# A change to a kernel

A Trainium2 kernel in raw Bass. Each change is traced through the code before it is run; then its result is given, and at the end why.

## The inputs

From the reference program:

~~~python
D_MODEL = 1024
BATCH = 1
SEQ = 512
DEPTH = 1
HEAD_DIM = 128
GDN_HEADS = 4
GDN_QK = GDN_HEADS * HEAD_DIM
GDN_V = GDN_HEADS * HEAD_DIM
GDN_CONV = 4
GDN_CHUNK = 64
NSA_HEADS = 4
NSA_KV_GROUPS = 1
NSA_HPG = NSA_HEADS // NSA_KV_GROUPS
NSA_Q = NSA_HEADS * HEAD_DIM
NSA_KV = NSA_KV_GROUPS * HEAD_DIM
CMP_LEN = 32
CMP_STRIDE = 16
SLC_BLOCK = 64
SLC_TOPK = 16
WINDOW = 512
NSA_Q_BLOCK = 64
FORCE_SCORE = 1.0e4
MEM_LEN = 256
XA_HEADS = 4
XA_HEAD_DIM = D_MODEL // XA_HEADS
D_FF = ((8 * D_MODEL // 3 + 255) // 256) * 256
ROPE_THETA = 10000.0
LN_EPS = 1e-5
RMS_EPS = 1e-6
NEG = -1.0e30
ATTN_SCALE = HEAD_DIM ** -0.5
DN_ALPHA = (2 * DEPTH) ** 0.25
DN_BETA = (8 * DEPTH) ** -0.25
IN_SPLITS = (3 * GDN_QK, GDN_V, GDN_HEADS, GDN_HEADS, NSA_Q, 6 * NSA_KV, 3 * NSA_HEADS, D_MODEL, D_MODEL)
N_IN = sum(IN_SPLITS)
kernel_name = "hybrid_gdn_nsa_deepnorm_block"
~~~

The reference program's inputs, by name, type and shape:

~~~text
x: float32 [1, 512, 1024]
mem: float32 [1, 256, 1024]
positions: int32 [1, 512]
w_in: float32 [1, 1024, 5396]
gdn_conv_w: float32 [1, 4, 1536]
gdn_a_log: float32 [1, 4]
gdn_dt_bias: float32 [1, 4]
gdn_norm_w: float32 [1, 128]
cmp_pos_k: float32 [1, 32, 128]
cmp_pos_v: float32 [1, 32, 128]
cmp_k_w1: float32 [1, 4096, 128]
cmp_k_w2: float32 [1, 128, 128]
cmp_v_w1: float32 [1, 4096, 128]
cmp_v_w2: float32 [1, 128, 128]
w_up_gdn: float32 [1, 512, 1024]
w_up_nsa: float32 [1, 512, 1024]
w_mix_out: float32 [1, 1024, 1024]
ln1_g: float32 [1, 1024]
ln1_b: float32 [1, 1024]
xa_wq: float32 [1, 1024, 1024]
xa_wk: float32 [1, 1024, 1024]
xa_wv: float32 [1, 1024, 1024]
xa_wo: float32 [1, 1024, 1024]
ln2_g: float32 [1, 1024]
ln2_b: float32 [1, 1024]
ffn_w_gate: float32 [1, 1024, 2816]
ffn_w_up: float32 [1, 1024, 2816]
ffn_w_down: float32 [1, 2816, 1024]
ln3_g: float32 [1, 1024]
ln3_b: float32 [1, 1024]
~~~

## The kernel

This version passes the check below. Parts that the changes do not touch are left out, as marked.

~~~python
from contextlib import ExitStack
import concourse.bass as bass
from concourse import mybir
F32 = mybir.dt.float32
F32R = mybir.dt.float32r
I32 = mybir.dt.int32
ALU = mybir.AluOpType
ACT = mybir.ActivationFunctionType
AX_X = mybir.AxisListType.X
P = 128
NEG = -1.0e30
LN_EPS, RMS_EPS = 1e-5, 1e-6
GDN_CONV = 4
CMP_LEN, CMP_STRIDE = 32, 16
C_LEVEL, C_IDENT, C_UPPER, C_ONES, C_CAUSAL, C_CMPADD, C_CMPVALID, C_COLS = 0, 7, 8, 9, 10, 11, 12, 13
# ... lines 16 to 20 left out
class Chunk:
    def __init__(self, first, i=0, stride=0):
        self.first, self.i, self.stride = first, i, stride
    def plus(self, k):
        return Chunk(self.first + k, self.i, self.stride)
    @property
    def slot(self):
        return self.first % 2
    def count(self, extra=0):
        return self.first + extra + self.stride * self.i if self.stride else self.first + extra
    def used(self, extra=0):
        return self.count(extra + 1)
    def slot_loads(self):
        n = 16 * (self.first // 2 + 1)
        return n + 16 * (self.stride // 2) * self.i if self.stride else n
class Chain:
    def __init__(self, eng, sem):
        self.eng, self.sem, self.base, self.n = eng, sem, 0, 0
# ... lines 39 to 52 left out
def build(nc, x, mem, positions, w_in, gdn_conv_w, gdn_a_log, gdn_dt_bias, gdn_norm_w, cmp_pos_k, cmp_pos_v,
          cmp_k_w1, cmp_k_w2, cmp_v_w1, cmp_v_w2, w_up_gdn, w_up_nsa, w_mix_out, ln1_g, ln1_b,
          xa_wq, xa_wk, xa_wv, xa_wo, ln2_g, ln2_b, ffn_w_gate, ffn_w_up, ffn_w_down, ln3_g, ln3_b, table, out):
    S, D = x.shape[1], x.shape[2]
    ML = mem.shape[1]
    KD = D // P
    R = S // P
# ... lines 60 to 63 left out
    FF = ffn_w_gate.shape[2]
    KF = FF // P
# ... lines 66 to 74 left out
    CH_XK, CH_XV, CH_XQ, CH_XO, CH_FF, CH_DOWN, CH_END = 33, 37, 41, 45, 49, 71, 82
# ... lines 76 to 78 left out
    with ctx:
        def sem(name):
            return ctx.enter_context(nc.semaphore(name))
# ... lines 82 to 86 left out
        def fixed(name, shape, dt=F32):
# ... lines 88 to 94 left out
        vecT = fixed("vecT", [P, 113])
# ... lines 96 to 100 left out
        whi = fixed("whi", [P, 2, 2048], F32R)
        wlo = fixed("wlo", [P, 2, 2048], F32R)
        xh = fixed("xh", [P, KD, S], F32R)
        xl = fixed("xl", [P, KD, S], F32R)
        RB = (o[0] + 31) // 32 * 32
        def reg(name, shape, at_kb, dt=F32):
            return sb(name, shape, dt, RB + int(at_kb * KB))
# ... lines 108 to 110 left out
        xnat = reg("xnat", [P, R, D], 96)
        vec = reg("vec", [113, P], 0)
# ... lines 113 to 137 left out
        rms_t = reg("rms_t", [P, H, S], 16)
        oah = reg("oah", [P, H, S], 0, F32R)
# ... lines 140 to 145 stand in the diff
        kcmpT = reg("kcmpT", [P, 32], 114.25)
        kcmp_t = reg("kcmp_t", [P, 2, 32], 114.375)
# ... lines 148 to 155 left out
        yh = reg("yh", [P, KD, S], 24, F32R)
        yl = reg("yl", [P, KD, S], 40, F32R)
# ... lines 158 to 170 stand in the diff
        assert RB + int(114.75 * KB) + base <= nc.sbuf_usable_end, RB + 114.75 * KB + base - nc.sbuf_usable_end
        def sm(a, n):
# ... lines 173 to 180 left out
        ident = cst[:, C_IDENT * P:(C_IDENT + 1) * P]
        upper = cst[:, C_UPPER * P:(C_UPPER + 1) * P]
        ones = cst[:, C_ONES * P:(C_ONES + 1) * P]
        causal = cst[:, C_CAUSAL * P:(C_CAUSAL + 1) * P]
# ... lines 185 to 192 left out
        pb = [banks_all[:, n, :] for n in range(8)]
        w_loaded = [sem("w_loaded0"), sem("w_loaded1")]
# ... lines 195 to 201 stand in the diff
                return
            act.wait_ge(w_loaded[n.slot], n.slot_loads())
            if n.first >= 2 or n.stride:
                act.wait_ge(w_used, n.used(-1))
            act.activation(whi[:, n.slot], wraw[:, n.slot], ACT.Copy).then_inc(w_hi, 1)
        def act_skip(act, chunks):
            act.sem_inc(w_hi, chunks)
        def pool_skip(pool, n):
            pool.wait_ge(w_used, n.used(1))
            pool.sem_inc(w_lo, 1)
        def pool_split(pool, n):
            pool.wait_ge(w_hi, n.count(1))
            pool.tensor_tensor(wlo[:, n.slot], wraw[:, n.slot], whi[:, n.slot].bitcast(F32),
                              ALU.subtract).then_inc(w_lo, 1)
        def load_chunk(sp, n, src, k, cols):
            if n.first >= 2 or n.stride:
                sp.wait_ge(w_lo, n.count(-1))
                if n.stride:
                    sp.sem_inc(loads_issued, 1)
            sp.dma_start(wraw[:, n.slot, 0:k * cols].rearrange("p (k c) -> p k c", k=k), src)\
              .then_inc(w_loaded[n.slot], 16)
        def rows(w):
            return w[0].rearrange("(k p) c -> p k c", p=P)
        def passes(ps, wt, xt, first, last):
            nc.tensor.matmul(ps, wt[1], xt[0], start=first, stop=False)
            nc.tensor.matmul(ps, wt[0], xt[1], start=False, stop=False)
            return nc.tensor.matmul(ps, wt[0], xt[0], start=False, stop=last)
        def pe_chunk_T(pe, n, act_h, act_l, kt, tiles, banks, n_tok, wait_bank):
            cols = tiles * P
            wh = whi[:, n.slot, 0:kt * cols].rearrange("p (k c) -> p k c", k=kt)
            wl = wlo[:, n.slot, 0:kt * cols].rearrange("p (k c) -> p k c", k=kt)
            pe.wait_ge(w_lo, n.count(1))
            for m in range(tiles):
                wait_bank(m)
                for k in range(kt):
                    c = slice(m * P, (m + 1) * P)
# ... lines 238 to 256 stand in the diff
        def pe_chunk_pair(pe, n, act_h, act_l, k0, kt, banks, first, between=None):
            for s, r in STAGGERED:
                m = n.plus(s)
                if r == 0:
                    pe.wait_ge(w_lo, m.count(1))
                if between:
                    between(s, r)
                wh = whi[:, m.slot].rearrange("p (k c) -> p k c", k=kt)
                wl = wlo[:, m.slot].rearrange("p (k c) -> p k c", k=kt)
                t = slice(r * P, (r + 1) * P)
                for i, bank in enumerate(banks):
                    c = slice(i * 512, (i + 1) * 512)
                    for k in range(kt):
                        a = k0 + s * kt + k
                        last = passes(pb[bank + r][:, :], (act_h[:, a, t], act_l[:, a, t]), (wh[:, k, c], wl[:, k, c]),
                                      first and s == 0 and k == 0, s == 1 and k == kt - 1)
                    if r == R - 1 and i == len(banks) - 1:
                        last.then_inc(w_used, 1)
                    elif s == 1:
                        last.then_inc(tile_ready, 1)
        turn = {k: (sem(f"turned_{k}"), sem(f"turned_hi_{k}"), sem(f"turned_lo_{k}")) for k in ("x", "mem", "x1", "x2")}
        def pe_turn(pe, key, src, nr, steps=range(KD), bank0=4):
            ps_ready, hi_done, lo_done = turn[key]
            g = R // nr
            for s in steps:
                if s >= 4:
                    pe.wait_ge(lo_done, s - 3)
                for k in range(g * s, g * s + g):
                    for r in range(nr):
                        c = (k % g * nr + r) * P
                        last = nc.tensor.transpose(pb[bank0 + s % 4][:, c:c + P], src[:, r, k * P:(k + 1) * P], ident)
                last.then_inc(ps_ready, 1)
        def turned(s, nt, bank0):
            return pb[bank0 + s % 4].rearrange("p (k t) -> p k t", t=nt)
        def act_turn(act, key, dst, nt, steps=range(KD), bank0=4):
            ps_ready, hi_done, lo_done = turn[key]
            g = S // nt
            for s in steps:
                act.wait_ge(ps_ready, s + 1)
                act.activation(dst[:, g * s:g * s + g, :], turned(s, nt, bank0), ACT.Copy).then_inc(hi_done, 1)
        def dve_turn(dve, key, hi, dst, nt, steps=range(KD), bank0=4):
            ps_ready, hi_done, lo_done = turn[key]
            g = S // nt
            for s in steps:
                dve.wait_ge(hi_done, s + 1)
                k = slice(g * s, g * s + g)
                dve.tensor_tensor(dst[:, k, :], turned(s, nt, bank0), hi[:, k, :].bitcast(F32), ALU.subtract)\
                   .then_inc(lo_done, 1)
        def pe_turn_row(pe, key, src, r):
            for a in range(2):
                for k in range(4):
                    c = (4 * a + k) * P
                    last = nc.tensor.transpose(pb[4 * (1 - a) + r][:, k * P:(k + 1) * P], src[:, r, c:c + P], ident)
                last.then_inc(turn[key][0], 1)
        def turned_row(a, r):
            return pb[4 * (1 - a) + r].rearrange("p (k t) -> p k t", t=P)
        def act_turn_row(act, key, dst, r):
            for a in range(2):
                act.wait_ge(turn[key][0], 2 * r + a + 1)
                act.activation(dst[:, 4 * a:4 * a + 4, r * P:(r + 1) * P], turned_row(a, r), ACT.Copy).then_inc(turn[key][1], 1)
        def dve_turn_row(dve, key, hi, dst, r):
            for a in range(2):
                dve.wait_ge(turn[key][1], 2 * r + a + 1)
                v = (slice(None), slice(4 * a, 4 * a + 4), slice(r * P, (r + 1) * P))
                dve.tensor_tensor(dst[v], turned_row(a, r), hi[v].bitcast(F32), ALU.subtract).then_inc(turn[key][2], 1)
        vec_ps, vec_done = sem("vec_ps"), sem("vec_done")
# ... lines 323 to 337 left out
        v_ps, v_done, o_ps, o_done, st_ps, st_done = (sem(k) for k in ("v_ps", "v_done", "o_ps", "o_done", "st_ps", "st_done"))
        oln_done = sem("oln_done")
# ... lines 340 to 345 stand in the diff
        y_done = sem("y_done")
        xn_loaded, mem_loaded = sem("xn_loaded"), sem("mem_loaded")
        lnp_loaded = {k: sem(f"lnp{k}_loaded") for k in (1, 2, 3)}
        ln_sum = {k: sem(f"ln{k}_sum") for k in (1, 2, 3)}
# ... lines 350 to 355 stand in the diff
            def __init__(self, name, groups, parts, width, key_tiles, scale, probs, probs_T, st):
                self.parts = parts
# ... lines 358 to 362 left out
        xat = Attention("xat", XH // 2, 4, lambda t: ML, lambda t: MR, XD ** -0.5, pxnat, pxT, xstats[:, :, :])
        def pe_attention(pe, at, scores, values, between=None, lag=2):
# ... lines 365 to 388 left out
        def act_attention(act, at, finish):
            for s in range(at.n + 6):
# ... lines 391 to 401 left out
                if 0 <= t < at.n:
# ... lines 403 to 407 left out
                    act.activation(at.probs_T[g % 2][:, :, 0:k, q * P:(q + 1) * P],
                                   banks_all[:, 2:4, 0:k * P].rearrange("p b (k q) -> p b k q", k=k),
                                   ACT.Copy).then_inc(at.t_done, 1)
# ... lines 411 to 440 left out
        x_rows = x.rearrange("a (r p) d -> p (a r) d", p=P)
        @block.sync
# ... lines 443 to 451 stand in the diff
                if steps // 2 > 1:
                    with sp.Fori(0, steps // 2) as i:
                        for j in range(2):
                            load_chunk(sp, Chunk(n0 + j, i, 2), src(i, j), k, cols)
                    rest = range(steps // 2 * 2, steps)
                else:
# ... lines 458 to 465 stand in the diff
            loads(CH_NSA, 5, lambda i, j: win[:, :, at(COL_QN + i * 512 + j * 256, 256)], KD, 256)
            for s in range(4):
                w1 = (cmp_k_w1, cmp_v_w1)[s // 2][0].rearrange("(l d) c -> d l c", d=P)
                load_chunk(sp, Chunk(CH_CMP + s), w1[:, 16 * (s % 2):16 * (s % 2) + 16, :], 16, P)
            upa, upb = rows(w_up_gdn), rows(w_up_nsa)
            with sp.Fori(0, 2) as i:
                c = Chunk(CH_COMB, i, 6)
                for g, (col, up) in enumerate(((COL_GATE + D, upb), (COL_GATE, upa))):
                    for j in range(2):
                        load_chunk(sp, c.plus(3 * g + j), win[:, :, at(col + i * 512 + j * 256, 256)], KD, 256)
                    load_chunk(sp, c.plus(3 * g + 2), up[:, :, at(i * 512, 512)], H, 512)
            sp.wait_ge(nsa.used, H)
            sp.dma_start(xnat[:, :, :], x_rows).then_inc(xn_loaded, 16)
            sp.wait_ge(oa_done, H)
            sp.dma_start(memnat[:, :, :], mem.rearrange("a (r p) d -> p (a r) d", p=P)).then_inc(mem_loaded, 16)
            def nat(w):
                w = rows(w)
                return lambda i, j: w[:, 4 * j:4 * j + 4, at(i * 512, 512)]
            def chan(w):
                w = rows(w)
# ... lines 486 to 493 left out
            wd = rows(ffn_w_down)
            for s in range(11):
                load_chunk(sp, Chunk(CH_DOWN + s), wd[:, 2 * s:2 * s + 2, :], 2, 1024)
            for r in range(R):
                sp.wait_ge(ln_done[3], r + 1)
                sp.dma_start(out_rows[:, r, :], xnat[:, r, :]).then_inc(out_stored, 16)
            sp.wait_ge(out_stored, 16 * R)
        @block.gpsimd
        def _(pool):
            with pool.Fori(0, CH_CMP // 2) as i:
# ... lines 504 to 514 left out
            with pool.Fori(0, (CH_END - n0) // 2) as i:
                for j in range(2):
                    pool_split(pool, Chunk(n0 + j, i, 2))
        @block.tensor
# ... lines 519 to 535 stand in the diff
            for j in range(2):
                if j:
                    pe.wait_ge(abg_tcopied, 1)
                    for c in range(R):
                        last = nc.tensor.transpose(pb[5][:, c * 20:(c + 1) * 20], abgT[:, c * P:(c + 1) * P],
                                                   ident[0:20, 0:20])
                    last.then_inc(abg_ps, 1)
                pe_chunk_T(pe, Chunk(CH_Z + j), xh, xl, KD, 2, (2 * j, 2 * j + 1), S,
                           lambda m, j=j: pe.wait_ge(conv_raw, 12 + 2 * j + m + 1))
            pe.wait_ge(cst_loaded, 32)
            with pe.Fori(0, 2) as i:
                for j in range(2):
                    pe_chunk_T(pe, Chunk(CH_NSA + j, i, 2), xh, xl, KD, 2, (2 * j, 2 * j + 1), S,
# ... lines 549 to 555 left out
            pe_chunk_T(pe, Chunk(CH_NSA + 4), xh, xl, KD, 2, (0, 1), S,
# ... lines 557 to 566 left out
            for s in range(4):
                n = Chunk(CH_CMP + s)
                a, half = s // 2, s % 2
                pe.wait_ge(w_loaded[n.slot], n.slot_loads())
# ... lines 571 to 575 left out
                last.then_inc(w_used, 1)
# ... lines 577 to 589 left out
            nc.tensor.matmul(pb[7][0:N_CMP, 384:384 + P], hcmp[:, 1, 0:N_CMP], w2v[:, :], start=True, stop=True).then_inc(kc_ps, 1)
# ... lines 591 to 681 left out
            for c in range(R):
# ... lines 683 to 691 left out
                if c < 2:
                    for k in range(R):
                        last = nc.tensor.transpose(pb[6 + c][:, k * P:(k + 1) * P], nsaT[:, 7 + 2 * c, k * P:(k + 1) * P], ident)
# ... lines 695 to 715 left out
                    last.then_inc(st_ps, 1)
                for h in range(H):
# ... lines 718 to 723 stand in the diff
                if s == 2:
                    for t in (2, 3):
# ... lines 726 to 731 left out
                    for h in range(H):
                        nc.tensor.matmul(pb[4 + h][:, :], ones, rms_t[:, h, :], start=True, stop=True).then_inc(osq_ps, 1)
# ... lines 734 to 740 stand in the diff
                    return
                if h >= 2:
# ... lines 743 to 753 left out
            with pe.Fori(0, 2) as i:
                for g, (ah, al) in enumerate(((obh, obl), (oah, oal))):
                    c = Chunk(CH_COMB + 3 * g, i, 6)
                    for j in range(2):
                        pe_chunk_T(pe, c.plus(j), xh, xl, KD, 2, (2 * j, 2 * j + 1), S,
# ... lines 759 to 763 left out
            for s in range(4):
                if s < 2:
                    pe.wait_ge(y_done, 4 + 4 * (s + 1))
                if s == 3:
                    pe.wait_ge(ln_sum[1], R)
                    pe.wait_ge(mem_loaded, 16)
                    pe_turn(pe, "mem", memnat, MR, range(4), bank0=0)
                pe_chunk_nat(pe, Chunk(CH_MIX + s), yh, yl, 4 * (s % 2), 4, R, 4 * (s // 2), s % 2 == 0, s % 2 == 1)
            pe.wait_ge(turn["mem"][2], 4)
            with pe.Fori(0, 2) as i:
                for j in range(2):
                    pe_chunk_T(pe, Chunk(CH_XK + j, i, 2), mh, ml, KD, 2, (2 * j, 2 * j + 1), ML,
                               lambda m, j=j: pe.wait_ge(km_done, 4 * i + 2 * j + m + 1))
            pe.wait_ge(km_done, 12)
            pe.wait_ge(ln_done[1], R)
            pe_turn(pe, "x1", xnat, R, range(0, 4))
            for s in range(4):
                pe_chunk_nat(pe, Chunk(CH_XV + s), mh, ml, 4 * (s % 2), 4, MR, 2 * (s // 2), s % 2 == 0, s % 2 == 1)
                if s == 0:
                    pe_turn(pe, "x1", xnat, R, range(4, KD))
            pe.wait_ge(vm_done, 4)
            pe.wait_ge(turn["x1"][2], KD)
            with pe.Fori(0, 2) as i:
                for j in range(2):
                    pe_chunk_T(pe, Chunk(CH_XQ + j, i, 2), xh, xl, KD, 2, (2 * j, 2 * j + 1), S,
                               lambda m, j=j: pe.wait_ge(q_done, 4 * i + 2 * j + m + 1))
            pe.wait_ge(q_done, 12)
# ... lines 791 to 798 stand in the diff
                for d in range(2):
                    if h:
# ... lines 801 to 807 left out
            for s in range(2):
                pe.wait_ge(ox_lo, XH * (s + 1))
                pe_chunk_nat(pe, Chunk(CH_XO + s), xh, xl, 4 * s, 4, R, 4, s == 0, s == 1)
            pe.wait_ge(xat.t_done, xat.n)
            def turn_x2(s, r):
                if (s, r) in ((0, 3), (1, 3)):
                    t = s
                    pe.wait_ge(ln_done[2], t + 1)
                    pe_turn_row(pe, "x2", xnat, t)
            pe_chunk_pair(pe, Chunk(CH_XO + 2), xh, xl, 0, 4, (0,), True, turn_x2)
            for r in (2, 3):
                pe.wait_ge(ln_done[2], r + 1)
                pe_turn_row(pe, "x2", xnat, r)
            pe.wait_ge(turn["x2"][2], KD)
            with pe.Fori(0, KF // 2) as i:
                pe_chunk_T(pe, Chunk(CH_FF, i, 2), xh, xl, KD, 2, (0, 1), S,
# ... lines 824 to 833 stand in the diff
            act.sem_inc(conv_raw, 4)
            cw = gdn_conv_w[0].rearrange("i (t c) -> (i t) c", c=P)
            nv = GDN_CONV * 3 * H
            win = rows(w_in)
            act.dma_start(posi[:, :], positions[0].partition_broadcast(P)).then_inc(pos_loaded, 16)
            act.dma_start(vec[0:nv, :], cw).then_inc(vec_loaded, 16)
            act.dma_start(vec[nv:nv + 32, :], cmp_pos_k[0]).then_inc(vec_loaded, 16)
            act.dma_start(vec[nv + 32:nv + 64, :], cmp_pos_v[0]).then_inc(vec_loaded, 16)
            act.dma_start(vec[nv + 64:nv + 65, :], gdn_norm_w).then_inc(vec_loaded, 16)
            act.dma_start(alog, gdn_a_log[0].partition_broadcast(P)).then_inc(par_loaded, 16)
            act.dma_start(dtb, gdn_dt_bias[0].partition_broadcast(P)).then_inc(par_loaded, 16)
            act.dma_start(w2k[:, :], cmp_k_w2[0]).then_inc(w2_loaded, 16)
            act.dma_start(w2v[:, :], cmp_v_w2[0]).then_inc(w2_loaded, 16)
# ... lines 847 to 857 stand in the diff
            act.activation(sinX[:, :], rope_t[0][:, :], ACT.Sin).then_inc(rope_act, 1)
            act.wait_ge(abg_loaded, 32)
            act.activation(abg_h[:, :, :], abg_raw[:, :, :], ACT.Copy).then_inc(abg_hi, 1)
            def tile_done(n, m, tiles, ready):
                if m == tiles - 1:
                    act.wait_ge(w_used, n.used(1))
                else:
                    act.wait_ge(tile_ready, ready + m + 1)
            with act.Fori(0, 3) as i:
                for j in range(2):
                    n = Chunk(CH_CONV + j, i, 2)
                    for m in range(2):
                        tile_done(n, m, 2, TR_CONV + 2 * i + j)
                        act.wait_ge(conv_done, 4 * i + 2 * j + m + 1)
                        act.activation(pads[:, 2 * j + m, 16:16 + S], pb[2 * j + m][:, :], ACT.Copy).then_inc(conv_raw, 1)
                    act_split(act, n.plus(2))
            act.wait_ge(abg_t, 1)
            act.activation(abgT[:, :], pb[4][0:20, :], ACT.Copy).then_inc(abg_tcopied, 1)
# ... lines 876 to 921 left out
            for m in range(2):
                tile_done(n, m, 2, TR_NSA + 4)
                act.activation(nsaT[:, 8 + m, :], pb[m][:, :], ACT.Copy).then_inc(nsa_copied, 1)
            act_skip(act, 4)
            act.wait_ge(w_used, Chunk(CH_CMP + 3).used(1))
            act.activation(hcmp_nat[0:N_CMP, :, :], pb[7][0:N_CMP, 0:2 * P].rearrange("p (n c) -> p n c", n=2),
                           ACT.Silu).then_inc(hn_done, 1)
            for h in range(H):
                act.wait_ge(kv_ps, H + h + 1)
                act.activation(vnat[:, h, :], pb[4 + h][:, :], ACT.Copy).then_inc(vn_done, 1)
                if h == 0:
                    act.wait_ge(hc_ps, 1)
                    act.activation(hcmp[:, :, 0:N_CMP], pb[7][:, 256:320].rearrange("p (n c) -> p n c", n=2)[:, :, 0:N_CMP],
                                   ACT.Copy).then_inc(hc_done, 1)
                if h >= 2:
                    act_split(act, Chunk(CH_COMB + h - 2))
            for h in range(H):
# ... lines 939 to 942 left out
                if h:
                    act.wait_ge(dmin_done, h)
# ... lines 945 to 950 stand in the diff
            with act.Fori(0, 5) as i:
                for h in range(H):
                    act.wait_ge(y_ps, 4 * i + h + 5)
                    act.activation(Yinv[:, h, :], pb[h][:, :], ACT.Copy).then_inc(yi_done, 1)
            for h in range(H):
                act.wait_ge(wt_ps, h + 1)
                act.activation(wTneg[:, h, :], pb[4 + h][:, :], ACT.Copy, scale=-1.0).then_inc(wt_done, 1)
            def turned_probs(t, bank):
                act.wait_ge(ct_ps, t + 1)
                act.activation(pcT[:, :, t * P:(t + 1) * P], bank[0:32, :].rearrange("p (h q) -> p h q", h=H),
                               ACT.Copy).then_inc(ct_done, 1)
            for c in range(R):
                t = slice(c * P, (c + 1) * P)
                if c < 2:
                    act.wait_ge(vs_ps, c + 1)
                    act.activation(nsaT[:, 7 + 2 * c, :], pb[6 + c][:, :], ACT.Copy).then_inc(vs_done, 1)
# ... lines 967 to 969 left out
                act.activation(oT[:, :, t], pb[1].rearrange("p (h t) -> p h t", h=H), ACT.Copy).then_inc(o_done, 1)
# ... lines 971 to 976 left out
            def nsa_hi(h, part):
                if part == 0:
                    act.wait_ge(nsa.used, h + 1)
                    act.activation(obh[:, h, :], pb[h % 2][:, :], ACT.Copy).then_inc(act_freed, 1)
# ... lines 981 to 986 left out
            with act.Fori(0, 2) as i:
# ... lines 988 to 997 left out
            def norm_params(k, g, b):
                act.dma_start(lnp[k][:, 0, :], g[0].partition_broadcast(P)).then_inc(lnp_loaded[k], 16)
# ... lines 1000 to 1006 stand in the diff
                act_split(act, Chunk(CH_MIX + s + 2))
# ... lines 1008 to 1010 left out
            act.sem_inc(km_done, 4)
            for s in range(4):
                std(1, s)
# ... lines 1014 to 1020 stand in the diff
                n = Chunk(CH_XV + s)
                if s % 2:
                    for m in range(MR):
                        tile_done(n, m, MR, TR_XV + s // 2)
                        act.activation(vm[:, m, (s // 2) * 512:(s // 2 + 1) * 512], pb[2 * (s // 2) + m][:, :],
                                       ACT.Copy).then_inc(vm_done, 1)
                act_split(act, n.plus(2))
                if s == 0:
                    act_turn(act, "x1", xh, S, range(4, KD))
            act.sem_inc(q_done, 4)
            with act.Fori(0, 2) as i:
                for j in range(2):
# ... lines 1033 to 1040 stand in the diff
                for d in range(2):
# ... lines 1042 to 1047 stand in the diff
            std(2, 1)
            act_turn_row(act, "x2", xh, 0)
            act_split(act, Chunk(CH_FF))
            act_turn_row(act, "x2", xh, 1)
            std(2, 2)
            std(2, 3)
            act_turn_row(act, "x2", xh, 2)
            act_split(act, Chunk(CH_FF + 1))
            act_turn_row(act, "x2", xh, 3)
            act.sem_inc(ff_silu, 2)
            with act.Fori(0, KF // 2) as i:
                for m in range(2):
                    tile_done(Chunk(CH_FF, i, 2), m, 2, TR_FF + 2 * i)
                    act.wait_ge(ff_done, 2 * i + m + 1)
# ... lines 1062 to 1064 left out
            for s in range(9):
                act_split(act, Chunk(CH_DOWN + s + 2))
# ... lines 1067 to 1069 left out
        def _(dve):
            ch = Chain(dve, dve_chain)
# ... lines 1072 to 1078 stand in the diff
            ch.link(dve.tensor_copy(r3, posi[:, :]))
            ch.link(dve.tensor_scalar(r0, r3, invf, None, ALU.mult))
            ch.link(dve.tensor_scalar(r1, r0, 1.0 / TWO_PI, ROUND, ALU.mult, ALU.add))
            ch.link(dve.tensor_scalar(r1, r1, ROUND, None, ALU.subtract))
# ... lines 1083 to 1092 left out
            dve.tensor_tensor(abg_l[:, :, :], abg_raw[:, :, :], abg_h[:, :, :].bitcast(F32), ALU.subtract).then_inc(abg_lo, 1)
            def tile_done(n, m, tiles, ready):
                if m == tiles - 1:
                    dve.wait_ge(w_used, n.used(1))
                else:
                    dve.wait_ge(tile_ready, ready + m + 1)
            dve.wait_ge(vec_done, 1)
            with dve.Fori(0, 3) as i:
# ... lines 1101 to 1121 left out
            dve.tensor_tensor(s_x.rearrange("p (c h) -> p c h", h=H), abg_v[:, :, 0:4],
                              dtb.unsqueeze(1).to_broadcast([P, R, H]), ALU.add).then_inc(scal_dve, 1)
# ... lines 1124 to 1147 left out
            dve.tensor_tensor(etail, gcgl[:, 16:32], gcgl[:, 0:16], ALU.subtract).then_inc(gc_done, 1)
# ... lines 1149 to 1176 left out
            dve.wait_ge(kc_ps, 1)
# ... lines 1178 to 1203 left out
            for h in range(H):
# ... lines 1205 to 1207 left out
                dve.tensor_tensor(units(Xinv[:, h, :]), ident.unsqueeze(1).to_broadcast([P, R, P]),
                                  units(Zinv[:, h, :]), ALU.subtract).then_inc(xi_done, 1)
            for h in range(H):
                dve.tensor_tensor(decay[:, h, :], pb[4 + h][:, :], decay[:, h, :], ALU.mult).then_inc(attn_done, 1)
            with dve.Fori(0, 5) as i:
# ... lines 1213 to 1215 left out
                for h in range(H):
                    dve.wait_ge(x_ps, 4 * i + h + 1)
                    dve.tensor_tensor(Xinv[:, h, :], Xinv[:, h, :], pb[4 + h][:, :], ALU.subtract).then_inc(xi_done, 1)
# ... lines 1219 to 1221 left out
            for h in range(H):
                dve.wait_ge(x_ps, 4 * 5 + h + 1)
                dve.tensor_tensor(Yinv[:, h, :], Yinv[:, h, :], pb[4 + h][:, :], ALU.subtract).then_inc(yi_done, 1)
            def cmp_scores(t):
# ... lines 1226 to 1231 left out
                dve.tensor_tensor(pv, pv, ma.unsqueeze(2).to_broadcast([P, H, N_CMP]), ALU.subtract).then_inc(cs_sub, 1)
# ... lines 1233 to 1269 left out
            def nsa_lo(h, part):
# ... lines 1271 to 1273 left out
                dve.tensor_tensor(obl[:, h, :], pb[h % 2][:, :], obh[:, h, :].bitcast(F32), ALU.subtract).then_inc(dve_freed, 1)
# ... lines 1275 to 1279 left out
            for h in range(H):
# ... lines 1281 to 1285 left out
                dve.tensor_tensor(oal[:, h, :], oT[:, h, :], oah[:, h, :].bitcast(F32), ALU.subtract).then_inc(oa_done, 1)
            dve.sem_inc(y_done, 4)
            with dve.Fori(0, 2) as i:
                ch.loop(i, 4 * 2)
                for g in range(2):
                    n = Chunk(CH_COMB + 3 * g + 2, i, 6)
                    for m in range(4):
# ... lines 1293 to 1297 left out
                        else:
# ... lines 1299 to 1304 left out
                            dve.tensor_tensor(yl[:, t, :], merge[:, m:m + 1, :], yh[:, t, :].bitcast(F32),
                                              ALU.subtract).then_inc(y_done, 1)
            ch.end_loop(2)
            def norm(k, tile, bank, halves, after_half=lambda: None, beside_std=lambda r: None):
                st = lnst.rearrange("p (r a b) -> p r a b", a=2, b=6)
                sums = [0]
                def total(hf, r):
                    idx, nn = tile(hf, r)
                    if idx is None:
                        dve.wait_ge(w_used, Chunk(nn).used())
                    else:
                        dve.wait_ge(tile_ready, idx)
                    c = slice(hf * 512, (hf + 1) * 512)
                    dve.scalar_tensor_tensor(out=xnat[:, r, c], in0=xnat[:, r, c], scalar=ALPHA,
                                             in1=pb[bank(hf) + r][:, :], op0=ALU.mult, op1=ALU.add).then_inc(ln_sum[k], 1)
                    sums[0] += 1
                    dve.wait_ge(ln_sum[k], sums[0])
                    ch.do(dve.bn_stats(st[:, r, hf, :], xnat[:, r, c]))
                if halves:
                    for r in range(R):
                        total(0, r)
                    after_half()
                for r in range(R):
                    for hf in range(1 if halves else 0, 2):
                        total(hf, r)
                    ch.wait()
                    dve.bn_aggr(lnag[:, 2 * r:2 * r + 2], lnst[:, 12 * r:12 * r + 12]).then_inc(ln_var[k], 1)
                    beside_std(r)
                    if r == 0:
                        dve.wait_ge(lnp_loaded[k], 32)
                    dve.wait_ge(ln_var[k], r + 1)
                    dve.wait_ge(ln_std[k], r + 1)
                    v = xnat[:, r, :]
                    ch.do(dve.reciprocal(lnrs[:, r:r + 1], lnsd[:, r:r + 1]))
                    ch.link(dve.scalar_tensor_tensor(out=v, in0=v, scalar=lnag[:, 2 * r:2 * r + 1], in1=lnp[k][:, 0, :],
                                                     op0=ALU.subtract, op1=ALU.mult))
                    dve.scalar_tensor_tensor(out=v, in0=v, scalar=lnrs[:, r:r + 1], in1=lnp[k][:, 1, :],
                                             op0=ALU.mult, op1=ALU.add).then_inc(ln_done[k], 1)
# ... lines 1343 to 1351 stand in the diff
                    dve.wait_ge(ox_hi, 2 * h + d + 1)
                    dve.tensor_tensor(xl[:, 2 * h + d, :], pb[d][:, :], xh[:, 2 * h + d, :].bitcast(F32),
                                      ALU.subtract).then_inc(ox_lo, 1)
            dve_attention(dve, ch, xat, lambda g, t: None, x_lo)
            norm(2, proj_order(TR_XO, CH_XO), lambda hf: 4 * (1 - hf), True,
                 beside_std=lambda r: dve_turn_row(dve, "x2", xh, xl, r - 1) if r else None)
            dve_turn_row(dve, "x2", xh, xl, R - 1)
            dve.wait_ge(turn["x2"][2], KD)
            dve.sem_inc(ff_done, 2)
            with dve.Fori(0, KF // 2) as i:
                ch.loop(i, 2 * 2)
                for m in range(2):
# ... lines 1364 to 1366 left out
                    t = bass.ds(2 * i + m, 1)
                    ch.link(dve.tensor_copy(hh[:, t, :], silu_t[:, m:m + 1, :]))
                    dve.tensor_tensor(hl[:, t, :], silu_t[:, m:m + 1, :], hh[:, t, :].bitcast(F32),
                                      ALU.subtract).then_inc(ff_done, 1)
            ch.end_loop(KF // 2)
# ... lines 1372 to 1378 stand in the diff
        "ffn_w_down", "ln3_g", "ln3_b"]
def constant_table():
# ... lines 1381 to 1402 left out
def kernel(**inputs):
# ... lines 1404 to 1416 left out
    shape = tuple(inputs["x"].shape)
# ... lines 1418 to 1421 left out
~~~

## The check

Each version is built for the chip and then run in the instruction-level simulator with its race detector on. The run must end, and the outputs must be finite and agree with the reference within bounds. A version can fail by a data race, a semaphore race, a deadlock, NaN or inf, wrong values, a read of memory that it has not written, or a refusal by the build. The simulator fills memory that was never written with NaN and refuses most reads of bytes that still belong to an earlier tile. The race detector takes semaphore waits and drains, with what follows from them, as order. Queue order serves between TensorE's matmuls and transposes, except in the row-tile case below; on another engine it does not order a compute instruction's write after an earlier compute instruction's read, whatever the distance. It also counts as data races, when nothing orders them, two engines on one PSUM bank and 32-partition quadrant, reads included; two matmuls from different row tiles of one tiling mode into one bank and quadrant; and two Pool instructions in which different Q7 cores both read or both write the same 16 partitions, the cores being counted from each operand's start partition. A wait on an engine's compute instruction covers its earlier compute instructions. Most reads of SBUF or PSUM bytes last written under another tensor's name are refused, padding included.

## Change 1, to the kernel above

~~~diff
--- before.py
+++ after.py
@@ -140,6 +140,8 @@
         oal = reg("oal", [P, H, S], 8, F32R)
         w2k = reg("w2k", [P, HD], 112)
         w2v = reg("w2v", [P, HD], 112.5)
+        ident_r = reg("ident_r", [P, P], 112, F32R)
+        causal_r = reg("causal_r", [P, P], 112.5, F32R)
         vcmp = reg("vcmp", [32, HD], 113)
         stats = reg("stats", [P, 4, 32], 113.5)
         hcmp = reg("hcmp", [P, 2, 32], 114)
@@ -158,13 +160,15 @@
         memnat = reg("memnat", [P, MR, D], 16)
         mh = reg("mh", [P, KD, ML], 0, F32R)
         ml = reg("ml", [P, KD, ML], 8, F32R)
-        kmT = reg("kmT", [P, KD, ML], 56)
+        kmh = reg("kmh", [P, KD, ML], 56, F32R)
+        kml = reg("kml", [P, KD, ML], 88, F32R)
         vm = reg("vm", [P, MR, D], 64)
-        qT = reg("qT", [P, KD, S], 24)
+        qh = reg("qh", [P, KD, S], 24, F32R)
+        ql = reg("ql", [P, KD, S], 0, F32R)
         pxnat = [reg(f"pxnat{n}", [P, 2, ML], 16 + 2 * n) for n in range(3)]
         pxT = [reg(f"pxT{n}", [P, 2, MR, S], 40 + 8 * n) for n in range(2)]
         xstats = reg("xstats", [P, 4, 32], 22)
-        lnp = {k: reg(f"lnp{k}", [P, 2, D], 64 + 8 * k) for k in (1, 2, 3)}
+        lnp = {k: reg(f"lnp{k}", [P, 2, D], at) for k, at in ((1, 72), (2, 80), (3, 88))}
         hh = reg("hh", [P, KF, S], 0, F32R)
         hl = reg("hl", [P, KF, S], 44, F32R)
         silu_t = sb("silu_t", [P, 2, S], F32, rope_at)
@@ -195,7 +199,8 @@
         w_hi, w_lo, w_used, tile_ready = sem("w_hi"), sem("w_lo"), sem("w_used"), sem("tile_ready")
         loads_issued = sem("loads_issued")
         act_chain, dve_chain = sem("act_chain"), sem("dve_chain")
-        x_loaded, cst_loaded, vec_loaded = sem("x_loaded"), sem("cst_loaded"), sem("vec_loaded")
+        x_row_loaded = [sem(f"x_row{r}_loaded") for r in range(R)]
+        cst_loaded, vec_loaded = sem("cst_loaded"), sem("vec_loaded")
         abg_loaded, pos_loaded, par_loaded = sem("abg_loaded"), sem("pos_loaded"), sem("par_loaded")
         def act_split(act, n):
             if n.first >= CH_END:
@@ -238,19 +243,20 @@
                     last = passes(pb[banks[m]][:, 0:n_tok], (wh[:, k, c], wl[:, k, c]),
                                   (act_h[:, k, :], act_l[:, k, :]), k == 0, k == kt - 1)
                 last.then_inc(w_used if m == tiles - 1 else tile_ready, 1)
-        def pe_chunk_nat(pe, n, act_h, act_l, k0, kt, rts, bank0, first, final, cols=512):
+        def pe_chunk_nat(pe, n, act_h, act_l, k0, kt, rts, bank0, first, final):
             wh = whi[:, n.slot].rearrange("p (k c) -> p k c", k=kt)
             wl = wlo[:, n.slot].rearrange("p (k c) -> p k c", k=kt)
+            halves = wh.shape[2] // 512
             pe.wait_ge(w_lo, n.count(1))
             for r in range(rts):
                 t = slice(r * P, (r + 1) * P)
                 for k in range(kt):
                     a = (act_h[:, k0 + k, t], act_l[:, k0 + k, t])
-                    for hf in range(wh.shape[2] // 512):
+                    for hf in range(halves):
                         c = slice(hf * 512, (hf + 1) * 512)
-                        last = passes(pb[bank0 + r + 4 * hf][:, :], a, (wh[:, k, c], wl[:, k, c]),
+                        last = passes(pb[bank0 + r + (4 * (1 - hf) if halves == 2 else 0)][:, :], a, (wh[:, k, c], wl[:, k, c]),
                                       first and k == 0, final and k == kt - 1)
-                        if final and k == kt - 1 and not (r == rts - 1 and hf == wh.shape[2] // 512 - 1):
+                        if final and k == kt - 1 and not (r == rts - 1 and hf == halves - 1):
                             last.then_inc(tile_ready, 1)
             last.then_inc(w_used, 1)
         STAGGERED = ((0, 0), (0, 1), (1, 0), (0, 2), (1, 1), (0, 3), (1, 2), (1, 3))
@@ -340,6 +346,7 @@
         osq_done, osq_ps, orn_done, oa_done = (sem(k) for k in ("osq_done", "osq_ps", "orn_done", "oa_done"))
         nsa_copied, nsa_roped, w2_loaded, blk_done = sem("nsa_copied"), sem("nsa_roped"), sem("w2_loaded"), sem("blk_done")
         hc_ps, hc_done, kc_ps, kc_done, vc_done = (sem(k) for k in ("hc_ps", "hc_done", "kc_ps", "kc_done", "vc_done"))
+        mask_ready = sem("mask_ready")
         vs_ps, vs_done = sem("vs_ps"), sem("vs_done")
         cs_ps, cs_exp, cs_p, ct_ps, ct_done, cs_sub = (sem(k) for k in ("cs_ps", "cs_exp", "cs_p", "ct_ps", "ct_done", "cs_sub"))
         act_freed, dve_freed, ob_ready = sem("act_freed"), sem("dve_freed"), sem("ob_ready")
@@ -350,6 +357,7 @@
         ln_var = {k: sem(f"ln{k}_var") for k in (1, 2, 3)}
         ln_std = {k: sem(f"ln{k}_std") for k in (1, 2, 3)}
         ln_done = {k: sem(f"ln{k}_done") for k in (1, 2, 3)}
+        km_hi, q_hi = sem("km_hi"), sem("q_hi")
         km_done, vm_done, q_done, ox_ready, ox_hi, ox_lo = (sem(k) for k in ("km_done", "vm_done", "q_done", "ox_ready", "ox_hi", "ox_lo"))
         ff_silu, ff_done, out_stored = sem("ff_silu"), sem("ff_done"), sem("out_stored")
         class Attention:
@@ -443,9 +451,10 @@
         def _(sp):
             ic = slice(C_IDENT * P, (C_IDENT + 1) * P)
             sp.dma_start(cst[:, ic], table[:, ic]).then_inc(ident_loaded, 16)
+            win = rows(w_in)
+            load_chunk(sp, Chunk(0), win[:, :, 0:256], KD, 256)
             for r in range(R):
-                sp.dma_start(xnat[:, r, :], x_rows[:, r, :]).then_inc(x_loaded, 16)
-            win = rows(w_in)
+                sp.dma_start(xnat[:, r, :], x_rows[:, r, :]).then_inc(x_row_loaded[r], 16)
             def at(start, n):
                 return bass.ds(start, n)
             def loads(n0, steps, src, k, cols):
@@ -458,8 +467,7 @@
                     rest = range(steps)
                 for s in rest:
                     load_chunk(sp, Chunk(n0 + s), src(s // 2, s % 2), k, cols)
-            for s in range(2):
-                load_chunk(sp, Chunk(s), win[:, :, s * 256:(s + 1) * 256], KD, 256)
+            load_chunk(sp, Chunk(1), win[:, :, 256:512], KD, 256)
             for c in (slice(0, C_IDENT * P), slice((C_IDENT + 1) * P, C_COLS * P + 5)):
                 sp.dma_start(cst[:, c], table[:, c]).then_inc(cst_loaded, 16)
             loads(2, 6, lambda i, j: win[:, :, at(512 + i * 512 + j * 256, 256)], KD, 256)
@@ -519,17 +527,18 @@
         def _(pe):
             pe.sem_inc(w_used, 1)
             pe.wait_ge(ident_loaded, 16)
-            pe.wait_ge(x_loaded, 16 * R)
-            pe_turn(pe, "x", xnat, R)
+            for r in range(R):
+                pe.wait_ge(x_row_loaded[r], 16)
+                pe_turn_row(pe, "x", xnat, r)
+            pe.wait_ge(turn["x"][2], KD)
             pe.wait_ge(vec_loaded, 64)
-            nc.tensor.transpose(pb[0][:, 0:113], vec[:, :], ident[0:113, 0:113]).then_inc(vec_ps, 1)
-            pe.wait_ge(turn["x"][2], KD)
-            pe.wait_ge(vec_done, 1)
+            nc.tensor.transpose(pb[4][:, 0:113], vec[:, :], ident[0:113, 0:113]).then_inc(vec_ps, 1)
             with pe.Fori(0, 3) as i:
                 for j in range(2):
                     pe_chunk_T(pe, Chunk(CH_CONV + j, i, 2), xh, xl, KD, 2, (2 * j, 2 * j + 1), S,
                                lambda m, j=j: pe.wait_ge(conv_raw, 4 * i + 2 * j + m + 1))
             pe.wait_ge(abg_lo, 1)
+            pe.wait_ge(vec_done, 1)
             for k in range(KD):
                 last = passes(pb[4][:, :], (abg_h[:, k, :], abg_l[:, k, :]), (xh[:, k, :], xl[:, k, :]), k == 0, k == KD - 1)
             last.then_inc(abg_t, 1)
@@ -718,6 +727,7 @@
                     last = nc.tensor.matmul(pb[1][:, head(h)], vnew[:, h, :], decay[:, h, t], start=c == 0 and h == 0,
                                             stop=h == H - 1)
                 last.then_inc(o_ps, 1)
+            pe.wait_ge(mask_ready, 2)
             pe.wait_ge(cs_sub, R)
             pe.wait_ge(ct_done, 2)
             def between(s):
@@ -734,7 +744,7 @@
             def scores(h, b, t, ps):
                 w = (t + 1) * P
                 nc.tensor.matmul(ps[:, 0:w], nsaT[:, h, t * P:(t + 1) * P], nsaT[:, 6 + 2 * b, 0:w], start=True, stop=False)
-                return nc.tensor.matmul(ps[:, w - P:w], ident, causal, start=False, stop=True)
+                return nc.tensor.matmul(ps[:, w - P:w], ident_r[:, :], causal_r[:, :], start=False, stop=True)
             def values(h, part, pt):
                 bank = pb[h % 2]
                 if part:
@@ -791,8 +801,8 @@
             def xscores(g, b, t, ps):
                 h = 2 * g + b
                 for d in range(2):
-                    last = nc.tensor.matmul(ps[:, 0:ML], qT[:, 2 * h + d, t * P:(t + 1) * P], kmT[:, 2 * h + d, :],
-                                            start=d == 0, stop=d == 1)
+                    c, q = 2 * h + d, slice(t * P, (t + 1) * P)
+                    last = passes(ps[:, 0:ML], (qh[:, c, q], ql[:, c, q]), (kmh[:, c, :], kml[:, c, :]), d == 0, d == 1)
                 return last
             def xvalues(g, b, pt):
                 h = 2 * g + b
@@ -824,10 +834,21 @@
                            lambda m: pe.wait_ge(ff_silu, 2 * i + m + 1))
                 pe_chunk_T(pe, Chunk(CH_FF + 1, i, 2), xh, xl, KD, 2, (2, 3), S,
                            lambda m: pe.wait_ge(ff_done, 2 * i + m + 1))
-            pe.wait_ge(ff_done, 2 + KF)
-            for s in range(9):
-                pe_chunk_nat(pe, Chunk(CH_DOWN + s), hh, hl, 2 * s, 2, R, 0, s == 0, False)
-            pe_chunk_pair(pe, Chunk(CH_DOWN + 9), hh, hl, 18, 2, (0, 4), False)
+            n = Chunk(CH_DOWN)
+            pe.wait_ge(w_lo, n.count(1))
+            wh = whi[:, n.slot].rearrange("p (k c) -> p k c", k=2)
+            wl = wlo[:, n.slot].rearrange("p (k c) -> p k c", k=2)
+            for hf in range(2):
+                pe.wait_ge(ff_done, (2 + KF) if hf else 4)
+                for r in range(R):
+                    for k in range(2):
+                        t, c = slice(r * P, (r + 1) * P), slice(hf * 512, (hf + 1) * 512)
+                        last = passes(pb[4 * (1 - hf) + r][:, :], (hh[:, k, t], hl[:, k, t]), (wh[:, k, c], wl[:, k, c]),
+                                      k == 0, False)
+            last.then_inc(w_used, 1)
+            for s in range(1, 9):
+                pe_chunk_nat(pe, Chunk(CH_DOWN + s), hh, hl, 2 * s, 2, R, 0, False, False)
+            pe_chunk_pair(pe, Chunk(CH_DOWN + 9), hh, hl, 18, 2, (4, 0), False)
         @block.scalar
         def _(act):
             ch = Chain(act, act_chain)
@@ -847,11 +868,11 @@
             act.wait_ge(abg_zero, 1)
             act.dma_start(abg_raw[:, :, 0:8], win[:, :, COL_A:COL_A + 8]).then_inc(abg_loaded, 16)
             act.dma_start(abg_raw[:, :, 8:20], win[:, :, COL_GN:COL_GN + 12]).then_inc(abg_loaded, 16)
-            act_turn(act, "x", xh, S, range(0, 4))
             act_split(act, Chunk(0))
-            act_turn(act, "x", xh, S, range(4, KD))
+            for r in range(R):
+                act_turn_row(act, "x", xh, r)
             act.wait_ge(vec_ps, 1)
-            act.activation(vecT[:, :], pb[0][:, 0:113], ACT.Copy).then_inc(vec_done, 1)
+            act.activation(vecT[:, :], pb[4][:, 0:113], ACT.Copy).then_inc(vec_done, 1)
             act_split(act, Chunk(1))
             act.wait_ge(rope_arg, 1)
             act.activation(cosT[:, :], rope_t[1][:, :], ACT.Sin).then_inc(rope_act, 1)
@@ -945,6 +966,9 @@
                     act.activation(decay[:, h - 1, :], decay[:, h - 1, :], ACT.Exp).then_inc(dexp_done, 1)
             act.wait_ge(dmin_done, H)
             act.activation(decay[:, H - 1, :], decay[:, H - 1, :], ACT.Exp).then_inc(dexp_done, 1)
+            act.wait_ge(kc_ps, 1)
+            act.activation(ident_r[:, :], ident, ACT.Copy).then_inc(mask_ready, 1)
+            act.activation(causal_r[:, :], causal, ACT.Copy).then_inc(mask_ready, 1)
             for h in range(H):
                 act.wait_ge(y_ps, h + 1)
                 act.activation(Yinv[:, h, :], pb[h][:, :], ACT.Copy).then_inc(yi_done, 1)
@@ -1000,7 +1024,6 @@
                 act.dma_start(lnp[k][:, 1, :], b[0].partition_broadcast(P)).then_inc(lnp_loaded[k], 16)
             norm_params(1, ln1_g, ln1_b)
             norm_params(2, ln2_g, ln2_b)
-            norm_params(3, ln3_g, ln3_b)
             for s in range(4):
                 if s == 3:
                     act_turn(act, "mem", mh, ML, range(4), bank0=0)
@@ -1014,7 +1037,7 @@
                 n = Chunk(CH_XK + s)
                 for m in range(2):
                     tile_done(n, m, 2, TR_XK + s)
-                    act.activation(kmT[:, 2 * s + m, :], pb[2 * (s % 2) + m][:, 0:ML], ACT.Copy).then_inc(km_done, 1)
+                    act.activation(kmh[:, 2 * s + m, :], pb[2 * (s % 2) + m][:, 0:ML], ACT.Copy).then_inc(km_hi, 1)
                 act_split(act, n.plus(2))
             act_turn(act, "x1", xh, S, range(0, 4))
             for s in range(4):
@@ -1033,8 +1056,8 @@
                     n = Chunk(CH_XQ + j, i, 2)
                     for m in range(2):
                         tile_done(n, m, 2, TR_XQ + 2 * i + j)
-                        act.activation(qT[:, bass.ds(4 * i + 2 * j + m, 1), :], pb[2 * j + m].unsqueeze(1),
-                                       ACT.Copy).then_inc(q_done, 1)
+                        act.activation(qh[:, bass.ds(4 * i + 2 * j + m, 1), :], pb[2 * j + m].unsqueeze(1),
+                                       ACT.Copy).then_inc(q_hi, 1)
                     act_split(act, n.plus(2))
             def x_hi(g, b):
                 h = 2 * g + b
@@ -1042,6 +1065,7 @@
                     act.wait_ge(xat.used, 2 * h + d + 1)
                     act.activation(xh[:, 2 * h + d, :], pb[d][:, :], ACT.Copy).then_inc(ox_hi, 1)
             act_attention(act, xat, x_hi)
+            norm_params(3, ln3_g, ln3_b)
             act_split(act, Chunk(CH_XO + 2))
             act_split(act, Chunk(CH_XO + 3))
             std(2, 0)
@@ -1072,7 +1096,8 @@
             dve.memset(abg_raw[:, :, :], 0.0).then_inc(abg_zero, 1)
             for b in range(4):
                 dve.memset(pads[:, b, 0:16], 0.0).then_inc(conv_done, 1)
-            dve_turn(dve, "x", xh, xl, S)
+            for r in range(R):
+                dve_turn_row(dve, "x", xh, xl, r)
             dve.wait_ge(pos_loaded, 16)
             dve.wait_ge(cst_loaded, 32)
             r0, r1, r2, r3 = (t[:, :] for t in rope_t)
@@ -1343,9 +1368,23 @@
             def proj_order(tr, n0):
                 return lambda hf, r: (tr + 3 * hf + r + 1, None) if r < R - 1 else (None, n0 + 2 * hf + 2)
             dve.wait_ge(xn_loaded, 16)
+            def km_lo(s):
+                for m in range(2):
+                    c = 2 * s + m
+                    dve.wait_ge(km_hi, c + 1)
+                    dve.tensor_tensor(kml[:, c, :], pb[2 * (s % 2) + m][:, 0:ML], kmh[:, c, :].bitcast(F32),
+                                      ALU.subtract).then_inc(km_done, 1)
             norm(1, proj_order(TR_MIX, CH_MIX), lambda hf: 4 * hf, True,
-                 after_half=lambda: dve_turn(dve, "mem", mh, ml, ML, range(4), bank0=0))
+                 after_half=lambda: dve_turn(dve, "mem", mh, ml, ML, range(4), bank0=0),
+                 beside_std=lambda r: km_lo(r - 1) if r else None)
+            km_lo(R - 1)
             dve_turn(dve, "x1", xh, xl, S)
+            with dve.Fori(0, 2) as i:
+                for m in range(4):
+                    dve.wait_ge(q_hi, 4 * i + m + 1)
+                    t = bass.ds(4 * i + m, 1)
+                    dve.tensor_tensor(ql[:, t, :], pb[m].unsqueeze(1), qh[:, t, :].bitcast(F32), ALU.subtract)\
+                       .then_inc(q_done, 1)
             def x_lo(g, b):
                 h = 2 * g + b
                 for d in range(2):
@@ -1372,7 +1411,7 @@
             def down_order(hf, r):
                 m = 2 * r + hf
                 return (TR_DOWN + m + 1, None) if m < 2 * R - 1 else (None, CH_END)
-            norm(3, down_order, lambda hf: 4 * hf, False)
+            norm(3, down_order, lambda hf: 4 * (1 - hf), False)
 _INS = ["x", "mem", "positions", "w_in", "gdn_conv_w", "gdn_a_log", "gdn_dt_bias", "gdn_norm_w", "cmp_pos_k",
         "cmp_pos_v", "cmp_k_w1", "cmp_k_w2", "cmp_v_w1", "cmp_v_w2", "w_up_gdn", "w_up_nsa", "w_mix_out",
         "ln1_g", "ln1_b", "xa_wq", "xa_wk", "xa_wv", "xa_wo", "ln2_g", "ln2_b", "ffn_w_gate", "ffn_w_up",
~~~

### Trace

**Step 1. The hunks.**
- `ident_r`, `causal_r`: F32R at 112 and 112.5, over `w2k`/`w2v`.
- `kmT` becomes `kmh` (56) and `kml` (88); `qT` becomes `qh` (24) and `ql` (0); `lnp` places are respelled.
- `x_loaded` becomes four `x_row_loaded`; new `mask_ready`, `km_hi`, `q_hi`.
- `pe_chunk_nat`: no `cols`; with two halves the banks are `4 * (1 - hf)`.
- SP: chunk 0 ahead of the x rows, chunk 1 after.
- PE start: row turns; vec transpose moves to bank 4; the `vec_done` wait moves later.
- PE: `mask_ready` wait, F32R mask matmul, three-pass `xscores`, down chunk 0 written out, pair banks (4, 0).
- ACT: row turns, masks, hi copies, `norm_params(3)` later.
- DVE: row turns, `km_lo`, `ql` loop, `norm(3)` banks.

**Step 2. Row turns at the start.** `pe_turn_row` writes bank `4 * (1 - a) + r`: row 0 uses 4 then 0, row 1 uses 5 then 1, row 3 uses 7 then 3. Each of the eight banks is written once, so no reuse wait is needed. ACT waits 2r+a+1 on the first semaphore (1 to 8), DVE the same values on the second. DVE posts 8 in all, and `pe.wait_ge(turn["x"][2], KD)` asks 8. Each row waits its own DMA semaphore for 16. The argument orders `(act, key, dst, r)` and `(dve, key, hi, dst, r)` match the calls.

**Step 3. Can the vec transpose in bank 4 collide?** It follows the KD wait, so DVE's read of bank 4 is over. ACT reads it after `vec_ps`. The next PE write to bank 4 is abg, after `pe.wait_ge(vec_done, 1)`. The conv loop between uses banks 0 to 3. Could conv results land on `vec` (offset 0) before the transpose reads it? Conv consumers wait on later PE instructions, which cover the transpose; DVE also waits `vec_done` before its conv loop. ACT order is chunk 0 split, rows, vec, chunk 1 split. Chunk 0 split waits only on SP's load, issued without waits. Nothing circular there.

**Step 4. Mask copies.** 128 fp32 columns are 512 bytes, so `ident_r` covers 112 to 112.5 and `causal_r` 112.5 to 113, exactly `w2k` and `w2v`. Are the weights still read? ACT does `act.wait_ge(kc_ps, 1)`; the visible increment sits on the `w2v` matmul, after which `w2k`'s use on PE would also be covered. Lines 577 to 588 are left out; an earlier `kc_ps` increment there cannot be excluded on the page. The reads of `cst` follow PE's `cst_loaded` wait through `kc_ps`. `kc_ps` needs ACT's `hc_done`, issued earlier in ACT's order, so no cycle is visible. PE waits `mask_ready` 2 before the attention. Both mask operands are F32R, written under their own names by ACT; values 1, 0 and -1e30 survive rounding well enough. `xnat` reload spans 96 to 112 (4·1024·4 = 16 KiB) and stops short of the masks.

**Step 5. `kml` against `lnp3`.** `kml` is 8·256·4 = 8 KiB, 88 to 96, the same bytes as `lnp3`. First, who used those bytes before? The old code issued the `lnp3` DMA from ACT before the mix loop, at a point where passing waits had freed them. DVE now writes after `km_hi`, which ACT posts later than that point. Later, `norm_params(3)` follows `act_attention(act, xat, x_hi)`, whose last `x_hi` waits `xat.used` 2·3+1+1 = 8; those value matmuls follow all score matmuls on PE. The overwriting DMA is held behind every read. `hl` ends at 44+44 = 88, so it does not touch `lnp3`.

**Step 6. `ql` over `mh` and `ml`.** `ql` is 16 KiB, 0 to 16. PE reads `mh`/`ml` in the XK and XV chunks. DVE's first `ql` write waits `q_hi` 1, after ACT waited on an XQ tile, which follows XV on PE. Closed by that chain.

**Step 7. `km_done` and the interleaving in `norm(1)`.** ACT adds 4, then DVE adds 8. PE tile c waits c+1: c=4 needs 5, meaning `km_lo` of tile 0 has read bank 0. The final wait is 12. ACT's 4 precedes any `km_hi`, hence any DVE increment.
Does DVE deadlock? At r=0 there is no `km_lo`. At r=1 `bn_aggr` posts `ln_var` 2, then `km_lo(0)` waits `km_hi` 2. ACT reaches XK0 after `std(1, 0)`, which needs only `ln_var` 1; PE's XK0 needs mem turned, done in `after_half`. At r=3 `km_lo(2)` waits 6; ACT needs `ln_var` 3, and PE XK2 needs `km_done` 6, given by `km_lo(0)`. XK3 needs 8, given by `km_lo(1)`. Last, `km_lo(3)` waits 8 and ACT needs `ln_var` 4, already posted. The chain unwinds. Banks: XK is on 0 to 3, `norm(1)` half 1 on 4 to 7; ACT and DVE share a bank only in sequence through `km_hi`.

**Step 8. XQ.** DVE index 4i+m with bank m equals ACT's 4i+2j+m with bank 2j+m. `q_done` ends at 4+8 = 12. In PE's second trip, tile 4 waits 5, so bank 0 has been read by both. `passes` gives ql·kmh, qh·kml, qh·kmh, starting at d=0 and stopping at d=1; PE has waited 12 on both counts.

**Step 9. Down projection.** KF = 2816/128 = 22. Chunk 0, hf=0 writes banks 4 to 7 reading `hh[:, 0:2]`; `ff_done` 4 = 2+2 covers tiles 0 and 1. Banks 4 to 7 were freed by the `x2` KD wait. FF's last readers hold banks 0 to 3; hf=1 goes there after 24 = 2+KF. `w_used` gets one increment. Does `start` clear anything live? The skill's PSUM page says such a matmul clears its whole bank on the quadrants it writes; each bank holds one (hf, r) group, started only at k=0. Chunks 1 to 8 use `4 * (1 - hf)`, pair banks (4, 0), and `norm(3)` reads `4 * (1 - hf)`: hf 0 on 4 to 7 everywhere. `tile_ready` order is still hf 0 then hf 1 per row, matching `down_order`. The mix, XV and XO calls have kt=4, so halves is 1 and the offset 0, as before.

**Step 10. Loads.** Chunk 0 and 1 need no waits and keep slot order; `win` is defined before use. No wait on the removed `x_loaded` is visible.

**Step 11. Weighing.** No fault is established. The riskiest new accesses are `causal_r` over `w2v`, held by `act.wait_ge(kc_ps, 1)` if the visible increment is the first, and `kml` under `lnp3`, held by the `xat.used` waits. A data race at the masks would be the likeliest failure. The forecast is a pass.

Verdict before the run: it passes the check (chance of passing: 83 in 100).

### Result

The version passed the check.

## Why change 1 passed

A near version failed with a data race:

~~~text
RaceCondition: Single-core race (core 0)
WRITE(hl_135) without proper synchronization with prior op WRITE(lnp3_133) that updates lnp3_loaded to 16, but this WRITE only waited on lnp3_loaded >= 0. The prior op is SDMA packets on HWDGE queue of Activation (qActDynamicHW) engines 0,1,2,3,4,5,6,7,8,9,10,11,12,13,14,15 (#15 on engine 0).
Prior Instruction I-4405 : ACT DMACopy out=[dt.float32@lnp3_133_set:[[2048, 128], [1, 1024]]] in=[dt.float32@in_ln3_g_set:[[0, 128], [1, 1024]]] queue=qActDynamicHW mode=Copy oob_is_err=True cce_op=AluOpType.bypass single_packet=False ant_dge_precooked=True  update:S[lnp3_loaded]+=16
[cut]
~~~

From that version to this one:

~~~diff
--- before.py
+++ after.py
@@ -169,5 +169,5 @@
         pxT = [reg(f"pxT{n}", [P, 2, MR, S], 40 + 8 * n) for n in range(2)]
         xstats = reg("xstats", [P, 4, 32], 22)
-        lnp = {k: reg(f"lnp{k}", [P, 2, D], at) for k, at in ((1, 72), (2, 80), (3, 72))}
+        lnp = {k: reg(f"lnp{k}", [P, 2, D], at) for k, at in ((1, 72), (2, 80), (3, 88))}
         hh = reg("hh", [P, KF, S], 0, F32R)
         hl = reg("hl", [P, KF, S], 44, F32R)
@@ -1051,5 +1051,4 @@
                 if s == 0:
                     act_turn(act, "x1", xh, S, range(4, KD))
-            norm_params(3, ln3_g, ln3_b)
             act.sem_inc(q_done, 4)
             with act.Fori(0, 2) as i:
@@ -1067,4 +1066,5 @@
                     act.activation(xh[:, 2 * h + d, :], pb[d][:, :], ACT.Copy).then_inc(ox_hi, 1)
             act_attention(act, xat, x_hi)
+            norm_params(3, ln3_g, ln3_b)
             act_split(act, Chunk(CH_XO + 2))
             act_split(act, Chunk(CH_XO + 3))
~~~

The tightest place is the address and load time of `lnp3`. `hl` is 22 × 512 × 4 bytes, 44 KiB, so it spans 44 to 88. `lnp3` is 2 × 1024 × 4 bytes, 8 KiB, and here stands at 88 to 96, just past it. Those bytes also hold `kml`, which the cross-attention scores read, so `norm_params(3, ln3_g, ln3_b)` stands after `act_attention(act, xat, x_hi)`. The last `act.wait_ge(xat.used, 2 * h + d + 1)` there asks for 8, which puts the DMA behind PE's score reads.

The near version had `(3, 72)`, so `lnp3` covered 72 to 80, inside `hl` (tiles 14 to 17). It was loaded before the XQ loop. DVE's `hl` writes come before the only wait on that load, `dve.wait_ge(lnp_loaded[k], 32)` in `norm(3)`. The message names this pair: WRITE(hl_135) after WRITE(lnp3_133), having waited on `lnp3_loaded >= 0`. The deciding rule is the message's: a write over a DMA's destination must be ordered after that DMA, for example by a wait on that DMA's semaphore. The DMA page also makes the full count the sign that data has landed. By the addresses, `hl` would also have overwritten the parameters before `norm(3)` read them. Address 88 with the earlier load place was not run; it would likely have met PE's reads of `kml`.

The trace in hindsight. The forecast was right. Step 5 decided it: it added `hl` up to 88, clear of `lnp3`, and put the late DMA behind `xat.used` 8. Step 11 ranked the masks as the likeliest race, while the near version broke at `lnp3` and `hl`; the mask copies showed no race. Step 4 rested on left-out lines for the first `kc_ps` increment and for `hc_done`; the pass shows the detector saw no unordered overwrite of `w2k` or `w2v` in this run. Step 5 leaned on unseen waits before the old `lnp3` load and on the unseen body of `act_attention`; step 7 on the unseen body of `std`. The clean run settles these for the simulator, not for the chip.

To carry over. When a parameter buffer loaded by DMA is moved among overlaid buffers, add up the byte ranges of every later tenant and check that each writer either misses those bytes or waits for the load and its readers. Check the place of the DMA as well, against the readers of the buffer it replaces.
